# A change to a kernel

A Trainium2 kernel in raw Bass. Each change is traced through the code before it is run; then its result is given, and at the end why.

## The inputs

From the reference program:

~~~python
D_MODEL = 1024
BATCH = 1
SEQ = 128
DEPTH = 1
DEC_BATCH = 1
DEC_SEQ = 512
PAST_LEN = 128
GRID_W = 64
HEAD_DIM = 64
N_HEADS = 12
N_KV_HEADS = 4
GQA_GROUP = N_HEADS // N_KV_HEADS
ATTN_DIM = N_HEADS * HEAD_DIM
KV_DIM = N_KV_HEADS * HEAD_DIM
F_GROUPS = 4
F_HD = 64
F_DIM = F_GROUPS * F_HD
MIX_DIM = F_DIM + ATTN_DIM
IN_DIM = F_DIM + ATTN_DIM + 2 * KV_DIM
WINDOW = 128
Q_BLOCK = 128
ROPE_THETA = 10000.0
N_EXPERTS = 64
TOP_K = 8
N_EXPERT_GROUPS = 8
TOPK_GROUPS = 4
EXPERT_DIM = 256
SHARED_DIM = 256
ROUTED_SCALE = 2.5
MOE_BLOCK = 128
EPS = 1e-6
kernel_name = 'hybrid_fourier_swa_moe_diffusion_step'
_drawn_inputs = setup_inputs
def setup_inputs(seed: int = 0) -> dict:
    key = jax.random.key(seed)
    ks = jax.random.split(key, 24)
    f32 = jnp.float32
    def nrm(k, shape, scale):
        return jax.random.normal(k, shape, f32) * scale
    D = D_MODEL
    return {
        'x_prompt': nrm(ks[0], (BATCH, SEQ, D), 1.0),
        'x_sample': nrm(ks[1], (DEC_BATCH, DEC_SEQ, D), 1.0),
        'cache_k': nrm(ks[2], (DEC_BATCH, DEPTH, PAST_LEN, N_KV_HEADS, HEAD_DIM), 1.0),
        'cache_v': nrm(ks[3], (DEC_BATCH, DEPTH, PAST_LEN, N_KV_HEADS, HEAD_DIM), 1.0),
        'c': nrm(ks[4], (DEC_BATCH, D), 1.0),
        'c_ctx': nrm(ks[5], (D,), 1.0),
        'w_mod': nrm(ks[6], (DEPTH, D, 6 * D), 0.5 * D ** -0.5),
        'b_mod': nrm(ks[7], (DEPTH, 6 * D), 0.02),
        'norm1': 1.0 + nrm(ks[8], (DEPTH, D), 0.05),
        'w_in': nrm(ks[9], (DEPTH, D, IN_DIM), D ** -0.5),
        'w_fourier': nrm(ks[10], (DEPTH, F_GROUPS, F_HD, F_HD), F_HD ** -0.5),
        'sink': nrm(ks[11], (DEPTH, N_HEADS), 0.5),
        'w_out': nrm(ks[12], (DEPTH, MIX_DIM, D), MIX_DIM ** -0.5),
        'norm2': 1.0 + nrm(ks[13], (DEPTH, D), 0.05),
        'w_router': nrm(ks[14], (DEPTH, D, N_EXPERTS), D ** -0.5),
        'router_bias': nrm(ks[15], (DEPTH, N_EXPERTS), 0.01),
        'w_gate': nrm(ks[16], (DEPTH, N_EXPERTS, D, EXPERT_DIM), D ** -0.5),
        'w_up': nrm(ks[17], (DEPTH, N_EXPERTS, D, EXPERT_DIM), D ** -0.5),
        'w_down': nrm(ks[18], (DEPTH, N_EXPERTS, EXPERT_DIM, D), EXPERT_DIM ** -0.5),
        'ws_gate': nrm(ks[19], (DEPTH, D, SHARED_DIM), D ** -0.5),
        'ws_up': nrm(ks[20], (DEPTH, D, SHARED_DIM), D ** -0.5),
        'ws_down': nrm(ks[21], (DEPTH, SHARED_DIM, D), SHARED_DIM ** -0.5),
        'norm_f': 1.0 + nrm(ks[22], (D,), 0.05),
    }
def setup_inputs(seed=0):
    import zlib
    import numpy as np
    out = dict(_drawn_inputs(seed))
    spreads = {}
    factors = {'sink': 8.0}
    for name, (base, spread) in spreads.items():
        noise = np.random.default_rng([zlib.crc32(name.encode()), seed]).standard_normal(out[name].shape)
        drawn = base * np.exp(spread * noise) if base else spread * noise
        out[name] = __import__('jax').numpy.asarray(drawn.astype(out[name].dtype))
    for name, factor in factors.items():
        out[name] = (out[name] * factor).astype(out[name].dtype)
    return out
~~~

## The kernel

This version passes the check below. Parts that the changes do not touch are left out, as marked.

~~~python
from contextlib import ExitStack
import numpy as np
import concourse.bass as bass
from concourse import mybir
F32 = mybir.dt.float32
BF16 = mybir.dt.bfloat16
I32 = mybir.dt.int32
U32 = mybir.dt.uint32
ALU = mybir.AluOpType
ACT = mybir.ActivationFunctionType
AX = mybir.AxisListType.X
P = 128
D = 1024
KD = D // P
LAT = 4
T = 1 + LAT
# ... lines 17 to 22 left out
E = 64
TOPK = 8
F = 256
# ... lines 26 to 31 left out
UNITS = (5,) * 6 + (4,) * 14 + (3,) * 22 + (2,) * 22
EDGE, BEHIND, AHEAD = 8, 8, 6
def expert_order():
# ... lines 35 to 44 left out
    return tuple(order)
ORDER = expert_order()
FIRST = tuple(sum(UNITS[r] for r in ORDER[:n]) for n in range(E))
TILES = tuple((n, u) for n, r in enumerate(ORDER) for u in range(UNITS[r]))
NQ = len(TILES) // 4
LAST = tuple((FIRST[n] + UNITS[r] - 1) // 4 for n, r in enumerate(ORDER))
XOUTER, XINNER = 2, 7
XGROUPS = XOUTER * XINNER
# ... lines 53 to 59 stand in the diff
ROW = D + E
BIG = 65536.0
HIT = 1e30
C_ID, C_ONE, C_IOTA, C_VT, C_KEY, C_PERM, C_COL, C_N = 0, 128, 256, 384, 392, 456, 520, 525
D_ROPE, D_DFT, D_C64, D_S64, D_U, D_ML, D_MR, D_N = 0, 512, 768, 896, 1024, 1152, 1280, 1408
def shape_constants():
    a = np.arange(P)
    keep = np.zeros((P, C_N), np.float32)
# ... lines 68 to 88 left out
    for half, where in ((0, pos // 64), (1, pos % 64)):
# ... lines 90 to 115 left out
def build(nc, x_prompt, x_sample, cache_k, cache_v, c, c_ctx, w_mod, b_mod, norm1, w_in, w_fourier, sink,
# ... lines 117 to 119 left out
    with ctx:
        def sb(name, shape, dt=F32):
            return ctx.enter_context(nc.sbuf_tensor(name, shape, dt))
        def sem(name):
            return ctx.enter_context(nc.semaphore(name))
        h2_dram = nc.dram_tensor("h2_rows", (NTOK, ROW), F32, kind="Internal").ap()
        y_dram = nc.dram_tensor("expert_rows", (NROW, D), F32, kind="Internal").ap()
        mod_dram = nc.dram_tensor("mod_rows", (6, 2, D), F32, kind="Internal").ap()
        ring = sb("ring", [P, 4 * SLOT])
# ... lines 129 to 131 left out
        reg_b = sb("reg_b", [P, 6144])
        reg_y = sb("reg_y", [P, 2560])
        def view(reg, off, *dims):
            n = int(np.prod(dims))
            v = reg[:, off:off + n]
            if len(dims) == 2:
                v = v.rearrange("p (a b) -> p a b", a=dims[0])
            if len(dims) == 3:
                v = v.rearrange("p (a b c) -> p a b c", a=dims[0], b=dims[1])
            return v
        def slot(s):
            return s * SLOT
# ... lines 144 to 186 left out
        h2row = view(reg_y, 0, 2, D)
# ... lines 188 to 192 left out
        xg = view(reg_h, 0, 2, ROW)
        xg_t = view(reg_h, 2176, 2, KD * P)
        hh = view(reg_h, 4224, 2, F)
        sg = view(reg_p, 6144, 2, F)
        gm = view(reg_p, 6656, T, E)
# ... lines 198 to 205 stand in the diff
        h_t = view(reg_y, 2048, 2, 2 * P)
        keep = sb("keep", [P, C_N])
        ident, ones, iota = keep[:, C_ID:C_ID + P], keep[:, C_ONE:C_ONE + P], keep[:, C_IOTA:C_IOTA + P]
# ... lines 209 to 214 left out
        silu_w = view(reg_b, 5888, KD, R)
# ... lines 216 to 248 left out
        ecol = view(reg_b, 3904, NT)
        pick = view(reg_b, 4224, 2, E)
# ... lines 251 to 268 left out
        row_i = sb("row_i", [P, NT], U32)
        tok_i = sb("tok_i", [P, NT], U32)
        tokc = sb("tokc", [P, 2], U32)
        rowc = sb("rowc", [P, 2], U32)
        bank = [ctx.enter_context(nc.psum_tensor(f"bank{i}", [P, 512], F32)) for i in range(8)]
# ... lines 274 to 286 left out
        s_piece = [sem(f"mod_piece_in{i}") for i in range(8)]
# ... lines 288 to 355 left out
        s_gu = [sem(f"gate_up_slot{i}_then_rows_in") for i in range(SLOTS)]
        s_dn = [sem(f"down_slot{i}_then_rows_in") for i in range(SLOTS)]
        s_xw = sem("extra_weights_in")
# ... lines 359 to 372 left out
        s_xg = [sem(f"gathered{i}") for i in range(2)]
        s_idx = sem("pool_index_copied")
        s_pool = sem("pool_wait_passed")
        s_xt = sem("block_transposed")
        s_xa = sem("block_t_by_act")
        s_xb = sem("block_t_by_dve")
        s_g = sem("block_gate_up_done")
# ... lines 380 to 382 left out
        s_he = sem("block_h_t_ready")
        s_y = sem("block_down_done")
        s_ya = sem("block_y_by_act")
        s_yb = sem("block_y_by_dve")
        s_yo = [sem(f"scattered{i}") for i in range(2)]
        s_gc = sem("block_gates_ready")
        s_rowl = sem("last_token_row_in")
# ... lines 390 to 395 stand in the diff
        s_x3 = sem("x3_ready")
        s_fin = sem("outputs_ready")
        s_out = sem("outputs_out")
# ... lines 399 to 404 left out
        def later_piece(i):
            return pieces[i % 4], s_piece[i % 4], 16 * (i // 4 + 2)
# ... lines 407 to 410 left out
        homes = (view(ring, slot(3), SLOT), view(ring, slot(0), SLOT), view(ring, slot(1), SLOT), view(reg_p, 0, SLOT),
                 view(ring, slot(2), SLOT))
        def gate_up_in(n):
            return s_gu[n % SLOTS], 32 * (n // SLOTS + 1)
        def down_in(n):
            return s_dn[n % SLOTS], 16 * (n // SLOTS + 1)
        def at_least(eng, s, value):
            if not isinstance(value, int) or value > 0:
                eng.wait_ge(s, value)
        def w_gu(home):
            return home[:, 0:4096].rearrange("p (w k f) -> p k w f", w=2, k=KD)
        def w_dn(home):
# ... lines 423 to 449 stand in the diff
        wmod_v = w_mod[0].rearrange("(p k) n -> p k n", p=P)
        win_v = w_in[0].rearrange("(k p) n -> p k n", p=P)
        wout_f = w_out[0, 0:FD].rearrange("(k p) n -> p k n", p=P)
        wout_a = w_out[0, FD:D].rearrange("(a b g d) n -> b d a g n", a=2, b=2, g=3)
        @block.sync
        def _(sp):
            sp.dma_start(cv[:, 0, :], c_ctx.rearrange("(p k) -> p k", p=P)).then_inc(s_c, 16)
            sp.dma_start(cv[:, 1, :], c[0].rearrange("(p k) -> p k", p=P)).then_inc(s_c, 16)
            for k in range(KD):
                sp.dma_start(pieces[k], wmod_v[:, k, 0:2048]).then_inc(s_piece[k], 16)
# ... lines 460 to 482 left out
            sp.dma_start(ring[:, slot(2):slot(2) + 12 * P], dft_c).then_inc(s_ring[2], 16)
# ... lines 484 to 489 left out
            for b in range(2):
                half = slice(64 * b, 64 * b + 64)
# ... lines 492 to 505 left out
            def rows_of(w, e):
                return w[e] if isinstance(e, int) else w[bass.ds(e, 1)].rearrange("e p n -> (e p) n")
# ... lines 508 to 532 left out
            sp.wait_ge(s_xg[0], 16)
# ... lines 534 to 536 left out
            for n in range(SLOTS, E + 1):
                if n < E:
                    e[n] = sp.value_load(eid[0:1, n:n + 1], min_val=0, max_val=E - 1)
                    sp.wait_ge(s_g, LAST[n - SLOTS] + 1)
                    load_gate_up(n, e[n])
                if n > SLOTS:
                    sp.wait_ge(s_y, LAST[n - 1 - SLOTS] + 1)
                    load_down(n - 1, e[n - 1])
            sp.wait_ge(s_trip, 1)
            groups = sp.value_load(trip[0:1, 0:1], min_val=0, max_val=XGROUPS)
            with sp.Fori(0, XOUTER) as outer:
                with sp.If(outer * XINNER < groups):
                    with sp.Fori(0, XINNER) as inner:
                        i = outer * XINNER + inner
# ... lines 551 to 573 stand in the diff
                    sp.dma_start(token_rows(n), src[:, k:k + 2, :]).then_inc(rows_in(n)[0], 16)
                else:
                    sp.dma_start(token_rows(n)[:, 0, :], src[:, k, :]).then_inc(rows_in(n)[0], 16)
                    sp.dma_start(token_rows(n)[:, 1, :], src[:, k + 1, :]).then_inc(s_rowl, 16)
# ... lines 578 to 584 left out
        def _(pool):
# ... lines 586 to 607 left out
            for cond in range(2):
                pool.tensor_tensor(a2bc[:, cond, :], a2bc[:, cond, :], n2bc, ALU.mult).then_inc(s_a2, 1)
            for cond in range(2):
                pool.wait_ge(s_a2, cond + 1)
                pool.tensor_tensor(a2bc[:, cond, :], a2bc[:, cond, :], n2bc, ALU.add).then_inc(s_a2, 1)
            for t in range(T - 1):
                pool.wait_ge(s_x2, 2 * t + 2)
                pool.tensor_tensor(xs[:, t, :], xs[:, t, :], x2_tmp, ALU.add).then_inc(s_x2r, 1)
# ... lines 616 to 618 left out
            for t in range(T):
                pool.wait_ge(s_shs, t + 1)
                pool.tensor_tensor(sg_up[t], sg_up[t], up[:, t % 2, :], ALU.mult).then_inc(s_shh, 1)
            pool.wait_ge(s_tab, 1)
            for b in range(2):
                pool.tensor_copy(tokc[:, b:b + 1], tok_i[:, b:b + 1]).then_inc(s_idx, 1)
            pool.wait_ge(s_h2o[0], 48)
            pool.wait_ge(s_h2o[1], 32)
            pool.wait_ge(s_gmo, 16)
            def gather(p):
# ... lines 629 to 640 stand in the diff
                                        in_=yb[:, p, :], in_offset=None,
                                        bounds_check=NROW - 1, oob_is_err=False).then_inc(s_yo[p], 16)
            COPIES = 2 * NQ + 1
            pool.wait_ge(s_idx, 2)
            gather(0)
            gather(1)
            copies = [2]
            def next_gather(b):
                if b < NQ:
                    pool.wait_ge(s_xt, b - 1)
                    pool.wait_ge(s_gc, b - 1)
                    pool.tensor_copy(tokc[:, b % 2:b % 2 + 1], tok_i[:, b:b + 1]).then_inc(s_idx, 1)
                    copies[0] += 1
                    pool.wait_ge(s_idx, copies[0])
                    gather(b % 2)
            def next_scatter(b):
                copies[0] += 1
                scatter(b, b % 2, copies[0], scattered(b))
            next_gather(2)
# ... lines 660 to 677 stand in the diff
            groups = pool.value_load(trip[0:1, 0:1], min_val=0, max_val=XGROUPS)
            with pool.Fori(0, XOUTER) as outer:
                with pool.If(outer * XINNER < groups):
                    with pool.Fori(0, XINNER) as inner:
                        i = outer * XINNER + inner
# ... lines 683 to 696 stand in the diff
        def _(act):
            n_chain = [0]
            def link(ins):
                n_chain[0] += 1
                ins.then_inc(s_ac, 1)
                act.wait_ge(s_ac, n_chain[0])
# ... lines 703 to 707 left out
            act.activation(cw[:], cv[:], ACT.Exp, scale=-1.0).then_inc(s_cexp, 1)
# ... lines 709 to 713 left out
            def squares(first, end, count):
# ... lines 715 to 720 left out
                act.activation(rstd[:, first:end], ssq[:, first:end], ACT.Sqrt, scale=1.0 / D, bias=eps[:]).then_inc(s_std, 1)
# ... lines 722 to 724 left out
            def h1_half(t):
# ... lines 726 to 728 left out
                for k in range(4):
                    cond = min(t, 1)
                    last = act.activation(h1t[:, k, t * P:(t + 1) * P], bank[2][:, k * P:(k + 1) * P], ACT.Identity,
                                          scale=a1[:, k, cond:cond + 1], bias=sh1[:, k, cond:cond + 1])
# ... lines 733 to 870 left out
            def rows_of(t):
                act.wait_ge(s_hit, t + 1)
                if t >= 2:
                    act.wait_ge(s_tb, t - 1)
                with nc.allow_low_precision("zeros and multiples of 128 up to 5120 are exact"):
                    for k in range(TOPK):
                        last = act.activation(b_oh[t % 2][:, k, 0, :], hits[t % 2][:, k, :], ACT.Copy,
                                              scale=float((t * TOPK + k) * P - NROW))
                last.then_inc(s_ohr, 1)
# ... lines 880 to 890 left out
            def xt_half(b, p, source=bank[0]):
                act.wait_ge(s_xt, b + 1)
                act.copy(xg_t[:, p, 0:512], source[:, :]).then_inc(s_xa, 1)
            def h_t_out(cb, p):
                act.wait_ge(s_ht, cb + 1)
                act.copy(h_t[:, p, :], bank[4][:, 0:2 * P]).then_inc(s_he, 1)
            def y_half(cb, p, scattered, gate, source=5):
                act.wait_ge(s_y, cb + 1)
                at_least(act, s_yo[p], scattered)
                act.wait_ge(s_gc, cb + 1)
                act.activation(yb[:, p, 0:512], bank[source][:, :], ACT.Copy, scale=gate).then_inc(s_ya, 1)
            act.wait_ge(s_tab, 1)
            xt_half(0, 0)
            shared_h_t(3)
            shared_h_t(4)
            xt_half(1, 1)
            def silu(b, p):
                act.wait_ge(s_g, b + 1)
                at_least(act, s_h, b - 1)
# ... lines 910 to 932 stand in the diff
                with act.If(outer * XINNER < groups):
                    with act.Fori(0, XINNER) as inner:
# ... lines 935 to 945 stand in the diff
                               accum_out=ssq[:, 2 * T + t:2 * T + t + 1]).then_inc(s_ssq, 1)
                act.wait_ge(s_ssq, 3 + T + t + 1)
                act.activation(rstd[:, 2 * T + t:2 * T + t + 1], ssq[:, 2 * T + t:2 * T + t + 1], ACT.Sqrt,
                               scale=1.0 / D, bias=eps[:]).then_inc(s_std, 1)
        @block.vector
        def _(dve):
            n_chain = [0]
            def link(ins):
                n_chain[0] += 1
                ins.then_inc(s_dv, 1)
                dve.wait_ge(s_dv, n_chain[0])
# ... lines 957 to 968 left out
            def rows(q):
                dve.wait_ge(s_mpe, KD * (q + 1))
                if q:
                    dve.wait_ge(s_bias, 8 * 16)
                    dve.tensor_tensor(mod_rows[q], mod_rows[q], bank[q - 1][:, :], ALU.add).then_inc(s_mrow, 1)
# ... lines 974 to 1255 left out
            def shared_sum(t):
# ... lines 1257 to 1263 left out
                dve.tensor_tensor(xs[:, t, :], xs[:, t, :], sh_tmp, ALU.add).then_inc(s_shx, 1)
            def xt_half(b, p, source=bank[1]):
                dve.wait_ge(s_xt, b + 1)
                dve.tensor_copy(xg_t[:, p, 512:1024], source[:, :]).then_inc(s_xb, 1)
            def block_gates(b, p, expert, gate):
                dve.wait_ge(s_xt, b + 1)
                dve.scalar_tensor_tensor(pick[:, p, :], iota[:, 0:E], expert, xg[:, p, D:ROW], ALU.is_equal, ALU.mult,
                                         accum_out=gate).then_inc(s_gc, 1)
            def y_half(cb, p, scattered, gate, source=6):
                dve.wait_ge(s_y, cb + 1)
                at_least(dve, s_yo[p], scattered)
                dve.wait_ge(s_gc, cb + 1)
                dve.tensor_scalar(yb[:, p, 512:1024], bank[source][:, :], gate, None, ALU.mult).then_inc(s_yb, 1)
            shared_sum(0)
            shared_sum(1)
            def x_in(b):
                xt_half(b, b % 2, bank[xt_banks(b)[1]])
                block_gates(b, b % 2, ecol[:, b:b + 1], gate_s[:, b:b + 1])
            x_in(0)
            for t in range(2, T):
                shared_sum(t)
            x_in(1)
            def gated(b, p):
                dve.wait_ge(s_sg, b + 1)
                at_least(dve, s_ht, b - 1)
                dve.tensor_tensor(hh[:, p, :], sg[:, p, :], bank[2 + p][:, F:2 * F], ALU.mult).then_inc(s_h, 1)
# ... lines 1290 to 1318 stand in the diff
                with dve.If(outer * XINNER < groups):
                    with dve.Fori(0, XINNER) as inner:
                        i = outer * XINNER + inner
# ... lines 1322 to 1332 stand in the diff
                r = slice(2 * T + t, 2 * T + t + 1)
                dve.wait_ge(s_std, 3 + T + t + 1)
                link(dve.reciprocal(rstd[:, r], rstd[:, r]))
                dve.scalar_tensor_tensor(xs[:, t, :], xs[:, t, :], rstd[:, r], nfbc, ALU.mult, ALU.mult).then_inc(s_fin, 1)
            def first_rows(t):
# ... lines 1338 to 1352 stand in the diff
                last.then_inc(s_tq, 1)
                dve.wait_ge(s_tq, t + 1)
# ... lines 1355 to 1362 stand in the diff
                    finished(t - 1)
                joined(t)
                second_rows(t + 1)
            t = T - 1
            ahead = token_rows(4 * t)[:, 0, :]
# ... lines 1368 to 1374 stand in the diff
                last = dve.tensor_tensor(xs[:, t, cols], xs[:, t, cols], gated_sum[:, cols], ALU.add)
            last.then_inc(s_x3, 1)
            finished(T - 1)
        @block.tensor
        def _(pe):
            def xhat_t(t):
                pe.wait_ge(s_xh, t + 1)
                v = xh[:, t % 2, :].rearrange("p (k q) -> p k q", k=KD)
                for hf in range(2):
                    if t:
                        pe.wait_ge((s_h1a, s_h1b)[hf], t)
# ... lines 1386 to 1655 left out
            def gate_up(home, out, x_of, ks=range(KD)):
                w = w_gu(home)
                for k in ks:
                    last = pe.matmul(bank[out][:, :], x_of(k), w[:, k], start=(k == 0), stop=(k == KD - 1))
                return last
            def h_transposes(src):
                v = src.rearrange("p (q j) -> p j q", j=2)
                for j in range(2):
                    last = pe.transpose(bank[4][:, j * P:(j + 1) * P], v[:, j, :], ident)
                return last
            def down(home, outs, src):
                w = w_dn(home)
                for hf in range(2):
                    for j in range(2):
                        last = pe.matmul(bank[outs[hf]][:, :], src[:, j * P:(j + 1) * P], w[:, j, 512 * hf:512 * hf + 512],
                                         start=(j == 0), stop=(j == 1))
                return last
# ... lines 1673 to 1754 left out
            def block_transposes(b, p, gathered, banks=(0, 1)):
                pe.wait_ge(s_xg[p], gathered)
                v = xg[:, p, 0:D].rearrange("p (q k) -> p k q", k=KD)
                for k in range(KD):
                    last = pe.transpose(bank[banks[k // 4]][:, (k % 4) * P:(k % 4 + 1) * P], v[:, k, :], ident)
                last.then_inc(s_xt, 1)
            def x_in(b):
                if xt_banks(b)[0] == 5:
                    at_least(pe, s_ya, b - 2)
                    at_least(pe, s_yb, b - 2)
                block_transposes(b, b % 2, 16 * (b // 2 + 1), xt_banks(b))
            def block_h(cb, p):
                pe.wait_ge(s_h, cb + 1)
                at_least(pe, s_he, cb)
                h_transposes(hh[:, p, :]).then_inc(s_ht, 1)
            def block_gate_up(b):
                p = b % 2
                tiles = [n for n, u in TILES[4 * b:4 * b + 4]]
                pe.wait_ge(s_xa, b + 1)
                pe.wait_ge(s_xb, b + 1)
                at_least(pe, s_h, b - 1)
                for n in sorted(set(tiles)):
                    if FIRST[n] >= 4 * b:
                        pe.wait_ge(*gate_up_in(n))
                for k in range(KD):
                    for j, n in enumerate(tiles):
                        last = pe.matmul(bank[2 + p][R * j:R * j + R, :], xg_t[:, p, k * P + R * j:k * P + R * j + R],
                                         w_gu(homes[n % SLOTS])[:, k], start=(k == 0), stop=(k == KD - 1))
                last.then_inc(s_g, 1)
            def block_down(b):
# ... lines 1785 to 1793 stand in the diff
                    if FIRST[n] >= 4 * b:
                        pe.wait_ge(*down_in(n))
                for hf in range(2):
                    for i in range(2):
                        for j, n in enumerate(tiles):
                            last = pe.matmul(bank[y_banks(b)[hf]][R * j:R * j + R, :], h_t[:, p, i * P + R * j:i * P + R * j + R],
                                             w_dn(homes[n % SLOTS])[:, i, 512 * hf:512 * hf + 512], start=(i == 0), stop=(i == 1))
                last.then_inc(s_y, 1)
# ... lines 1802 to 1809 left out
            block_transposes(0, 0, 16)
            shared_h_t(4)
            shared_down(3)
            shared_down(4)
            pe.wait_ge(s_xa, 1)
# ... lines 1815 to 1838 stand in the diff
                    with pe.Fori(0, XINNER) as inner:
                        i = outer * XINNER + inner
# ... lines 1841 to 1873 stand in the diff
        "ws_down", "norm_f"]
_OUTS = [("y_prompt", (1, P, D)), ("y_sample", (1, LAT * P, D)), ("new_k", (1, 1, P, NKV, HD)),
# ... lines 1876 to 1891 left out
~~~

## The check

Each version is built for the chip and then run in the instruction-level simulator with its race detector on. The run must end, and the outputs must be finite and agree with the reference within bounds. A version can fail by a data race, a semaphore race, a deadlock, NaN or inf, wrong values, a read of memory that it has not written, or a refusal by the build. The simulator fills memory that was never written with NaN and refuses most reads of bytes that still belong to an earlier tile. The race detector takes semaphore waits and drains, with what follows from them, as order. Queue order serves between TensorE's matmuls and transposes, except in the row-tile case below; on another engine it does not order a compute instruction's write after an earlier compute instruction's read, whatever the distance. It also counts as data races, when nothing orders them, two engines on one PSUM bank and 32-partition quadrant, reads included; two matmuls from different row tiles of one tiling mode into one bank and quadrant; and two Pool instructions in which different Q7 cores both read or both write the same 16 partitions, the cores being counted from each operand's start partition. A wait on an engine's compute instruction covers its earlier compute instructions. Most reads of SBUF or PSUM bytes last written under another tensor's name are refused, padding included.

## Change 1, to the kernel above

~~~diff
--- before.py
+++ after.py
@@ -53,7 +53,7 @@
 XBLK = 4 * XGROUPS
 NT = NQ + XBLK
 SLOTS = 5
-RBUF = 2 * SLOTS
+RBUF = 12
 NROW = NTOK * TOPK
 SLOT = 6144
 LATER = 2 * KD
@@ -198,8 +198,9 @@
         gate_s = view(reg_p, 6976, NQ + 1)
         gate_x = reg_p[:, 6976 + NQ:6976 + NQ + 1]
         yb = view(reg_y, 0, 2, D)
-        token_hit = view(reg_b, 5120, T, P)
-        token_at = view(reg_b, 4944, T)
+        token_hit = (view(reg_b, 5120, T, P), view(reg_b, 3072, T, P))
+        token_at = view(reg_b, 4944, 2, T)
+        xt_x = xg[:, 0, 0:D]
         zeros = view(reg_b, 5120, D)
         gated_sum = view(reg_h, 0, D)
         squared = view(reg_h, D, D)
@@ -390,6 +391,9 @@
         s_du = sem("second_rows_summed_by_dve")
         s_zero = sem("zero_rows_out")
         s_kept = sem("kept_block_tokens_ready")
+        s_epe = sem("extra_block_steps_by_pe")
+        s_eact = sem("extra_block_steps_by_act")
+        s_edve = sem("extra_block_steps_by_dve")
         s_fr = sem("token_rows_read")
         s_tp = sem("token_rows_summed_by_pe")
         s_tq = sem("pe_sums_read")
@@ -423,27 +427,38 @@
             return home[:, 4096:SLOT].rearrange("p (k n) -> p k n", k=2)
         n_even, n_odd = (NQ + 1) // 2, NQ // 2
         PART = (0, 4, 2, 6)
-        ROWS_AT = tuple(slot(s) + 2048 * i for s in (0, 2, 3) for i in range(3)) + (slot(1),)
+        HOME_AT = {0: slot(3), 1: slot(0), 2: slot(1), 4: slot(2)}
+        ROWS_IN = ((4, 0), (4, 1), (4, 2), (1, 0), (1, 1), (0, 0), (0, 1), (2, 0), (2, 1), (1, 2), (0, 2), (2, 2))
+        PE_PAIRS = ((3,), (3,), (3,), (1, 3), (1, 3))
+        PE_BEFORE = tuple(sum(len(p) for p in PE_PAIRS[:t]) for t in range(T + 1))
         def token_rows(n):
-            return view(ring, ROWS_AT[n % RBUF], 2, D)
-        ROWS_BY = ((s_gu, 0), (s_gu, 1), (s_gu, 4), (s_dn, 0), (s_dn, 1), (s_dn, 4), (s_gu, 2), (s_gu, 3), (s_dn, 2), (s_dn, 3))
+            h, part = ROWS_IN[n % RBUF]
+            return view(ring, HOME_AT[h] + 2048 * part, 2, D)
         def rows_in(n):
-            by, i = ROWS_BY[n % RBUF]
-            return by[i], (32 if by is s_gu else 16) * len(range(i, E, SLOTS)) + 16 * (n // RBUF + 1)
+            i, turns = n % RBUF, 16 * (n // RBUF + 1)
+            if i < SLOTS:
+                return s_gu[i], 32 * len(range(i, E, SLOTS)) + turns
+            if i < 2 * SLOTS:
+                return s_dn[i - SLOTS], 16 * len(range(i - SLOTS, E, SLOTS)) + turns
+            return s_piece[i - 2 * SLOTS + 4], 16 + turns
+        def weights_read(n):
+            h, part = ROWS_IN[n]
+            last = LAST[max(e for e in range(E) if e % SLOTS == h)]
+            return (s_g if part < 2 else s_y), last + 1
         def freed(n):
             t, j = divmod(n, 4)
             if j == 0:
                 return s_fr, t + 1
-            if j == 2:
-                return s_du, t + 1
-            return s_tp, 2 * t + j // 2 + 1
-        KEPT = NQ - 1
+            if j in PE_PAIRS[t]:
+                return s_tp, PE_BEFORE[t] + PE_PAIRS[t].index(j) + 1
+            return s_du, t + 1
+        KEPT = NQ - 2
         def scattered(b):
             return 16 * (b // 2)
         def y_banks(b):
-            return (0, 1) if b == KEPT - 1 else (5, 6)
+            return (0, 1) if b == KEPT else (5, 6)
         def xt_banks(b):
-            return (5, 6) if b >= 2 and b % 2 == 0 else (0, 1)
+            return (5, 6) if b >= 2 and b % 2 == 0 and b < KEPT else (0, 1)
         wg_v = w_gate.rearrange("l e (p k) f -> (l e) p (k f)", p=P)
         wu_v = w_up.rearrange("l e (p k) f -> (l e) p (k f)", p=P)
         wd_v = w_down.rearrange("l e (p k) n -> (l e) p (k n)", p=P)
@@ -551,23 +566,19 @@
                         with sp.If(i < groups):
                             for j in range(4):
                                 x = sp.value_load(eid[0:1, bass.ds(i * 4 + E + j, 1)], min_val=0, max_val=E - 1)
-                                sp.wait_ge(s_y, i * 4 + NQ + j)
-                                sp.dma_start(homes[0][:, 0:2048], rows_of(wg_v, x)).then_inc(s_xw, 16)
-                                sp.dma_start(homes[0][:, 2048:4096], rows_of(wu_v, x)).then_inc(s_xw, 16)
-                                sp.dma_start(homes[0][:, 4096:SLOT], rows_of(wd_v, x)).then_inc(s_xw, 16)
+                                sp.wait_ge(s_y, KEPT)
+                                sp.wait_ge(s_epe, i * 16 + 4 * j + 1)
+                                sp.dma_start(homes[4][:, 0:2048], rows_of(wg_v, x)).then_inc(s_xw, 16)
+                                sp.dma_start(homes[4][:, 2048:4096], rows_of(wu_v, x)).then_inc(s_xw, 16)
+                                sp.dma_start(homes[4][:, 4096:SLOT], rows_of(wd_v, x)).then_inc(s_xw, 16)
             sp.wait_ge(s_y, KEPT)
             sp.wait_ge(s_yo[0], 16 * (n_even - 1))
-            sp.wait_ge(s_yo[1], groups * 64 + 16 * n_odd)
-            sp.wait_ge(s_zero, 16)
+            sp.wait_ge(s_yo[1], groups * 64 + 16 * (n_odd - 1))
+            sp.wait_ge(s_zero, 32)
             for n in range(4 * T):
                 t, j = divmod(n, 4)
-                if n == 6:
-                    sp.wait_ge(s_g, NQ)
-                if n == 8:
-                    sp.wait_ge(s_y, NQ)
-                if n >= RBUF:
-                    s, value = freed(n - RBUF)
-                    sp.wait_ge(s, value)
+                s, value = weights_read(n) if n < RBUF else freed(n - RBUF)
+                sp.wait_ge(s, value)
                 src = y_dram[t * P * TOPK:(t + 1) * P * TOPK, :].rearrange("(k p) d -> p k d", k=TOPK)
                 k = PART[j]
                 if n < 4 * T - 1:
@@ -629,12 +640,12 @@
                 pool.indirect_dma_start(out=xg[:, p, :], out_offset=None, in_=h2_dram,
                                         in_offset=bass.IndirectOffsetOnAxis(ap=tokc[:, p:p + 1], axis=0),
                                         bounds_check=NTOK - 1, oob_is_err=False).then_inc(s_xg[p], 16)
-            def scatter(cb, p, copied, earlier):
+            def scatter(cb, p, copied, earlier, by_act=None, by_dve=None):
                 at_least(pool, s_yo[p], earlier)
                 pool.sem_inc(s_pool, 1)
                 pool.tensor_copy(rowc[:, p:p + 1], row_i[:, bass.ds(cb, 1)]).then_inc(s_idx, 1)
-                pool.wait_ge(s_ya, cb + 1)
-                pool.wait_ge(s_yb, cb + 1)
+                pool.wait_ge(*(by_act or (s_ya, cb + 1)))
+                pool.wait_ge(*(by_dve or (s_yb, cb + 1)))
                 pool.wait_ge(s_idx, copied)
                 pool.sem_inc(s_pool, 1)
                 pool.indirect_dma_start(out=y_dram, out_offset=bass.IndirectOffsetOnAxis(ap=rowc[:, p:p + 1], axis=0),
@@ -660,18 +671,21 @@
             next_gather(3)
             pool.wait_ge(s_sht, T)
             pool.memset(zeros, 0.0).then_inc(s_idx, 1)
-            pool.tensor_copy(rowc[:, 0:1], row_i[:, KEPT:KEPT + 1]).then_inc(s_idx, 1)
-            copies[0] += 2
+            for b in (KEPT, KEPT + 1):
+                pool.tensor_copy(rowc[:, b % 2:b % 2 + 1], row_i[:, b:b + 1]).then_inc(s_idx, 1)
+            copies[0] += 3
             pool.wait_ge(s_idx, copies[0])
-            pool.indirect_dma_start(out=y_dram, out_offset=bass.IndirectOffsetOnAxis(ap=rowc[:, 0:1], axis=0),
-                                    in_=zeros, in_offset=None,
-                                    bounds_check=NROW - 1, oob_is_err=False).then_inc(s_zero, 16)
+            for p in range(2):
+                pool.indirect_dma_start(out=y_dram, out_offset=bass.IndirectOffsetOnAxis(ap=rowc[:, p:p + 1], axis=0),
+                                        in_=zeros, in_offset=None,
+                                        bounds_check=NROW - 1, oob_is_err=False).then_inc(s_zero, 16)
             for b in range(0, NQ, 2):
                 if b == 2:
-                    pool.wait_ge(s_zero, 16)
+                    pool.wait_ge(s_zero, 32)
                 if b:
                     next_scatter(b - 2)
-                    next_scatter(b - 1)
+                    if b - 1 < KEPT:
+                        next_scatter(b - 1)
                 next_gather(b + 4)
                 next_gather(b + 5)
             pool.wait_ge(s_trip, 1)
@@ -683,14 +697,17 @@
                         with pool.If(i < groups):
                             for j in range(4):
                                 b, done = i * 4 + NQ + j, i * 8 + COPIES + 2 * j
-                                pool.wait_ge(s_xt, b)
-                                pool.wait_ge(s_gc, b)
+                                pool.wait_ge(s_xt, KEPT + 1)
+                                pool.wait_ge(s_gc, KEPT + 1)
+                                pool.wait_ge(s_epe, i * 16 + 4 * j + 1)
+                                pool.wait_ge(s_edve, i * 16 + 4 * j + 1)
                                 pool.sem_inc(s_pool, 1)
                                 pool.tensor_copy(tokc[:, 1:2], tok_i[:, bass.ds(b, 1)]).then_inc(s_idx, 1)
                                 pool.wait_ge(s_idx, done + 1)
                                 pool.sem_inc(s_pool, 1)
                                 gather(1)
-                                scatter(b, 1, done + 2, i * 64 + 16 * (n_odd + j))
+                                scatter(b, 1, done + 2, i * 64 + 16 * (n_odd - 1 + j),
+                                        (s_eact, i * 16 + 4 * j + 5), (s_edve, i * 16 + 4 * j + 5))
             pool.wait_ge(s_xg[0], 16 * n_even)
             pool.wait_ge(s_xg[1], groups * 64 + 16 * n_odd)
         @block.scalar
@@ -910,23 +927,25 @@
                 act.activation(sg[:, p, :], bank[2 + p][:, 0:F], ACT.Silu).then_inc(s_sg, 1)
             def y_out(b):
                 y_half(b, b % 2, scattered(b), gate_s[:, b:b + 1], y_banks(b)[0])
+            act.sem_inc(s_eact, 1)
             act.wait_ge(s_shx, T)
-            for b in range(0, NQ, 2):
+            for b in range(0, KEPT - 1, 2):
                 if b:
                     y_out(b - 2)
-                if b == KEPT:
+                silu(b, 0)
+                if b:
                     y_out(b - 1)
-                silu(b, 0)
-                if b and b < KEPT:
-                    y_out(b - 1)
-                if b + 1 < NQ:
-                    silu(b + 1, 1)
+                silu(b + 1, 1)
                 h_t_out(b, 0)
-                for n in range(b + 2, min(b + 4, NQ)):
+                for n in range(b + 2, b + 4):
                     xt_half(n, n % 2, bank[xt_banks(n)[0]])
-                if b + 1 < NQ:
-                    h_t_out(b + 1, 1)
-            y_out(NQ - 1)
+                h_t_out(b + 1, 1)
+            y_out(KEPT - 3)
+            silu(KEPT - 1, 0)
+            y_out(KEPT - 2)
+            xt_half(KEPT + 1, 0, bank[xt_banks(KEPT + 1)[0]])
+            h_t_out(KEPT - 1, 0)
+            y_out(KEPT - 1)
             act.wait_ge(s_trip, 1)
             groups = act.value_load(trip[0:1, 0:1], min_val=0, max_val=XGROUPS)
             with act.Fori(0, XOUTER) as outer:
@@ -935,11 +954,23 @@
                         i = outer * XINNER + inner
                         with act.If(i < groups):
                             for j in range(4):
-                                b = i * 4 + NQ + j
-                                xt_half(b, 1)
-                                silu(b, 1)
-                                h_t_out(b, 1)
-                                y_half(b, 1, i * 64 + 16 * (n_odd + j), gate_x)
+                                act.wait_ge(s_xt, NQ)
+                                act.wait_ge(s_epe, i * 16 + 4 * j + 2)
+                                act.copy(xt_x[:, 0:512], bank[0][:, :]).then_inc(s_eact, 1)
+                                act.wait_ge(s_epe, i * 16 + 4 * j + 3)
+                                act.activation(sg[:, 0, :], bank[2][:, 0:F], ACT.Silu).then_inc(s_eact, 1)
+                                act.wait_ge(s_epe, i * 16 + 4 * j + 4)
+                                act.copy(h_t[:, 0, :], bank[4][:, 0:2 * P]).then_inc(s_eact, 1)
+                                act.wait_ge(s_epe, i * 16 + 4 * j + 5)
+                                act.wait_ge(s_yo[1], i * 64 + 16 * (n_odd - 1 + j))
+                                act.wait_ge(s_edve, i * 16 + 4 * j + 3)
+                                act.activation(yb[:, 1, 0:512], bank[5][:, :], ACT.Copy, scale=gate_x).then_inc(s_eact, 1)
+            silu(KEPT, 1)
+            silu(KEPT + 1, 0)
+            h_t_out(KEPT, 1)
+            y_half(KEPT, 1, groups * 64 + scattered(KEPT), gate_s[:, KEPT:KEPT + 1], y_banks(KEPT)[0])
+            h_t_out(KEPT + 1, 0)
+            y_out(KEPT + 1)
             for t in range(T):
                 act.wait_ge(s_x3, t + 1)
                 act.activation(squared, xs[:, t, :], ACT.Square,
@@ -1290,29 +1321,33 @@
             def y_out(b):
                 y_half(b, b % 2, scattered(b), gate_s[:, b:b + 1], y_banks(b)[1])
             def kept_tokens():
-                dve.wait_ge(s_zero, 16)
-                kept = slice(KEPT, KEPT + 1)
-                for t in range(T):
-                    last = dve.tensor_scalar(token_at[:, t:t + 1], tok_i[:, kept], float(-t * P), None, ALU.add)
+                dve.wait_ge(s_zero, 32)
+                for i in range(2):
+                    kept = slice(KEPT + i, KEPT + i + 1)
+                    for t in range(T):
+                        last = dve.tensor_scalar(token_at[:, i, t:t + 1], tok_i[:, kept], float(-t * P), None, ALU.add)
                 link(last)
-                for t in range(T):
-                    last = dve.tensor_scalar(token_hit[:, t, :], iota, token_at[:, t:t + 1], None, ALU.is_equal)
+                for i in range(2):
+                    for t in range(T):
+                        last = dve.tensor_scalar(token_hit[i][:, t, :], iota, token_at[:, i, t:t + 1], None, ALU.is_equal)
                 last.then_inc(s_kept, 1)
-            for b in range(0, NQ, 2):
+            dve.sem_inc(s_edve, 1)
+            for b in range(0, KEPT - 1, 2):
                 if b == 4:
                     kept_tokens()
                 if b:
                     y_out(b - 2)
-                if b == KEPT:
+                gated(b, 0)
+                if b:
                     y_out(b - 1)
-                gated(b, 0)
-                if b and b < KEPT:
-                    y_out(b - 1)
-                if b + 1 < NQ:
-                    gated(b + 1, 1)
-                for n in range(b + 2, min(b + 4, NQ)):
+                gated(b + 1, 1)
+                for n in range(b + 2, b + 4):
                     x_in(n)
-            y_out(NQ - 1)
+            y_out(KEPT - 3)
+            gated(KEPT - 1, 0)
+            y_out(KEPT - 2)
+            x_in(KEPT + 1)
+            y_out(KEPT - 1)
             dve.wait_ge(s_trip, 1)
             groups = dve.value_load(trip[0:1, 0:1], min_val=0, max_val=XGROUPS)
             with dve.Fori(0, XOUTER) as outer:
@@ -1322,11 +1357,18 @@
                         with dve.If(i < groups):
                             for j in range(4):
                                 b = i * 4 + NQ + j
-                                xt_half(b, 1)
-                                dve.wait_ge(s_ya, b)
-                                block_gates(b, 1, ecol[:, bass.ds(b, 1)], gate_x)
-                                gated(b, 1)
-                                y_half(b, 1, i * 64 + 16 * (n_odd + j), gate_x)
+                                dve.wait_ge(s_xt, NQ)
+                                dve.wait_ge(s_epe, i * 16 + 4 * j + 2)
+                                dve.tensor_copy(xt_x[:, 512:1024], bank[1][:, :]).then_inc(s_edve, 1)
+                                dve.wait_ge(s_eact, i * 16 + 4 * j + 1)
+                                dve.scalar_tensor_tensor(pick[:, 1, :], iota[:, 0:E], ecol[:, bass.ds(b, 1)], xg[:, 1, D:ROW],
+                                                         ALU.is_equal, ALU.mult, accum_out=gate_x).then_inc(s_edve, 1)
+                                dve.wait_ge(s_eact, i * 16 + 4 * j + 3)
+                                dve.tensor_tensor(hh[:, 0, :], sg[:, 0, :], bank[2][:, F:2 * F], ALU.mult).then_inc(s_edve, 1)
+                                dve.wait_ge(s_epe, i * 16 + 4 * j + 5)
+                                dve.wait_ge(s_yo[1], i * 64 + 16 * (n_odd - 1 + j))
+                                dve.wait_ge(s_edve, i * 16 + 4 * j + 3)
+                                dve.tensor_scalar(yb[:, 1, 512:1024], bank[6][:, :], gate_x, None, ALU.mult).then_inc(s_edve, 1)
             dve.wait_ge(s_nf, 16)
             dve.wait_ge(s_shx, T)
             def finished(t):
@@ -1338,15 +1380,23 @@
                 rows = token_rows(4 * t)
                 dve.wait_ge(*rows_in(4 * t))
                 link(dve.tensor_tensor(rows[:, 0, :], rows[:, 0, :], rows[:, 1, :], ALU.add))
+            def more_rows(t, j):
+                half, rows = token_rows(4 * t)[:, 0, :], token_rows(4 * t + j)
+                dve.wait_ge(*rows_in(4 * t + j))
+                link(dve.tensor_tensor(half, half, rows[:, 0, :], ALU.add))
+                last = dve.tensor_tensor(half, half, rows[:, 1, :], ALU.add)
+                if j == 2:
+                    last.then_inc(s_du, 1)
+                    dve.wait_ge(s_du, t + 1)
+                else:
+                    link(last)
             def second_rows(t):
-                half, rows = token_rows(4 * t)[:, 0, :], token_rows(4 * t + 2)
-                dve.wait_ge(*rows_in(4 * t + 2))
-                link(dve.tensor_tensor(half, half, rows[:, 0, :], ALU.add))
-                dve.tensor_tensor(half, half, rows[:, 1, :], ALU.add).then_inc(s_du, 1)
-                dve.wait_ge(s_du, t + 1)
+                for j in (1, 2):
+                    if j not in PE_PAIRS[t]:
+                        more_rows(t, j)
             def joined(t):
                 half = token_rows(4 * t)[:, 0, :]
-                dve.wait_ge(s_tp, 2 * t + 2)
+                dve.wait_ge(s_tp, PE_BEFORE[t + 1])
                 for hf in range(2):
                     cols = slice(512 * hf, 512 * hf + 512)
                     last = dve.tensor_tensor(half[:, cols], half[:, cols], bank[2 * (t % 2) + hf][:, :], ALU.add)
@@ -1355,8 +1405,13 @@
                 dve.tensor_tensor(gated_sum, half, g2bc[:, min(t, 1), :], ALU.mult).then_inc(s_fr, 1)
                 dve.wait_ge(s_fr, t + 1)
                 dve.tensor_tensor(xs[:, t, :], xs[:, t, :], gated_sum, ALU.add).then_inc(s_x3, 1)
+            gated(KEPT, 1)
             first_rows(0)
-            second_rows(0)
+            gated(KEPT + 1, 0)
+            more_rows(0, 1)
+            y_half(KEPT, 1, groups * 64 + scattered(KEPT), gate_s[:, KEPT:KEPT + 1], y_banks(KEPT)[1])
+            more_rows(0, 2)
+            y_out(KEPT + 1)
             for t in range(T - 1):
                 first_rows(t + 1)
                 if t:
@@ -1368,7 +1423,7 @@
             link(dve.tensor_tensor(ahead, ahead, g2bc[:, 1, :], ALU.mult))
             link(dve.tensor_tensor(xs[:, t, :], xs[:, t, :], ahead, ALU.add))
             finished(T - 2)
-            dve.wait_ge(s_tp, 2 * T)
+            dve.wait_ge(s_tp, PE_BEFORE[T])
             for hf in range(2):
                 cols = slice(512 * hf, 512 * hf + 512)
                 link(dve.tensor_tensor(gated_sum[:, cols], bank[2 * (t % 2) + hf][:, :], g2bc[:, 1, cols], ALU.mult))
@@ -1785,9 +1840,9 @@
                 p = b % 2
                 tiles = [n for n, u in TILES[4 * b:4 * b + 4]]
                 pe.wait_ge(s_he, b + 1)
-                at_least(pe, s_ya, b)
-                at_least(pe, s_yb, b)
-                if b % 2 == 0 or b == KEPT - 1:
+                at_least(pe, s_ya, min(b, KEPT))
+                at_least(pe, s_yb, min(b, KEPT))
+                if (b % 2 == 0 and b < KEPT - 1) or b == KEPT:
                     pe.wait_ge(s_xa, min(b + 3, NQ))
                     pe.wait_ge(s_xb, min(b + 3, NQ))
                 for n in sorted(set(tiles)):
@@ -1815,24 +1870,28 @@
             pe.wait_ge(s_xb, 1)
             block_transposes(1, 1, 16)
             pe.wait_ge(s_shm, T - 1)
-            for b in range(0, NQ, 2):
+            pe.sem_inc(s_epe, 1)
+            for b in range(0, KEPT - 1, 2):
                 if b:
                     block_down(b - 2)
-                if b == KEPT:
+                block_gate_up(b)
+                if b:
                     block_down(b - 1)
-                block_gate_up(b)
-                if b and b < KEPT:
-                    block_down(b - 1)
-                if b + 1 < NQ:
-                    block_gate_up(b + 1)
+                block_gate_up(b + 1)
                 block_h(b, 0)
                 if b == 0:
                     pe.wait_ge(s_shm, T)
-                for n in range(b + 2, min(b + 4, NQ)):
+                for n in range(b + 2, b + 4):
                     x_in(n)
-                if b + 1 < NQ:
-                    block_h(b + 1, 1)
-            block_down(NQ - 1)
+                block_h(b + 1, 1)
+            block_down(KEPT - 3)
+            block_gate_up(KEPT - 1)
+            block_down(KEPT - 2)
+            pe.wait_ge(s_xa, KEPT + 1)
+            pe.wait_ge(s_xb, KEPT + 1)
+            x_in(KEPT + 1)
+            block_h(KEPT - 1, 0)
+            block_down(KEPT - 1)
             groups = pe.value_load(trip[0:1, 0:1], min_val=0, max_val=XGROUPS)
             with pe.Fori(0, XOUTER) as outer:
                 with pe.If(outer * XINNER < groups):
@@ -1841,33 +1900,54 @@
                         with pe.If(i < groups):
                             for j in range(4):
                                 b = i * 4 + NQ + j
-                                block_transposes(b, 1, i * 64 + 16 * (n_odd + j + 1))
-                                pe.wait_ge(s_xa, b + 1)
-                                pe.wait_ge(s_xb, b + 1)
+                                pe.wait_ge(s_xa, NQ)
+                                pe.wait_ge(s_xb, NQ)
+                                pe.wait_ge(s_xg[1], i * 64 + 16 * (n_odd + j + 1))
+                                v = xg[:, 1, 0:D].rearrange("p (q k) -> p k q", k=KD)
+                                for k in range(KD):
+                                    last = pe.transpose(bank[k // 4][:, (k % 4) * P:(k % 4 + 1) * P], v[:, k, :], ident)
+                                last.then_inc(s_epe, 1)
+                                pe.wait_ge(s_eact, i * 16 + 4 * j + 2)
+                                pe.wait_ge(s_edve, i * 16 + 4 * j + 2)
                                 pe.wait_ge(s_xw, i * 192 + 48 * (j + 1))
-                                gate_up(homes[0], 3, lambda k: xg_t[:, 1, k * P:(k + 1) * P]).then_inc(s_g, 1)
-                                block_h(b, 1)
-                                pe.wait_ge(s_he, b + 1)
-                                pe.wait_ge(s_ya, b)
-                                pe.wait_ge(s_yb, b)
-                                down(homes[0], (5, 6), h_t[:, 1, :]).then_inc(s_y, 1)
+                                gate_up(homes[4], 2, lambda k: xt_x[:, k * P:(k + 1) * P]).then_inc(s_epe, 1)
+                                pe.wait_ge(s_edve, i * 16 + 4 * j + 4)
+                                pe.wait_ge(s_eact, i * 16 + 4 * j + 1)
+                                h_transposes(hh[:, 0, :]).then_inc(s_epe, 1)
+                                pe.wait_ge(s_eact, i * 16 + 4 * j + 4)
+                                pe.wait_ge(s_ya, KEPT)
+                                pe.wait_ge(s_yb, KEPT)
+                                pe.wait_ge(s_eact, i * 16 + 4 * j + 1)
+                                pe.wait_ge(s_edve, i * 16 + 4 * j + 1)
+                                down(homes[4], (5, 6), h_t[:, 0, :]).then_inc(s_epe, 1)
+            block_gate_up(KEPT)
+            block_gate_up(KEPT + 1)
+            block_h(KEPT, 1)
+            block_down(KEPT)
+            block_h(KEPT + 1, 0)
+            block_down(KEPT + 1)
             pe.wait_ge(s_kept, 1)
-            pe.wait_ge(s_ya, NQ)
-            pe.wait_ge(s_yb, NQ)
+            pe.wait_ge(s_ya, KEPT + 1)
+            pe.wait_ge(s_yb, KEPT + 1)
             for t in range(T):
                 if t >= 2:
                     pe.wait_ge(s_tq, t - 1)
-                for hf in range(2):
-                    pe.matmul(bank[2 * (t % 2) + hf][:, :], token_hit[:, t, :], yb[:, 0, 512 * hf:512 * hf + 512], start=True, stop=False)
-                for i in range(2):
-                    n = 4 * t + 1 + 2 * i
+                for i, p in ((0, 1), (1, 0)):
+                    if t == 0 and i:
+                        pe.wait_ge(s_ya, NQ)
+                        pe.wait_ge(s_yb, NQ)
+                    for hf in range(2):
+                        pe.matmul(bank[2 * (t % 2) + hf][:, :], token_hit[i][:, t, :], yb[:, p, 512 * hf:512 * hf + 512],
+                                  start=(i == 0), stop=False)
+                for j in PE_PAIRS[t]:
+                    n = 4 * t + j
                     pe.wait_ge(*rows_in(n))
                     for k in range(2):
                         if n == 4 * T - 1 and k == 1:
                             pe.wait_ge(s_rowl, 16)
                         for hf in range(2):
                             last = pe.matmul(bank[2 * (t % 2) + hf][:, :], ident, token_rows(n)[:, k, 512 * hf:512 * hf + 512],
-                                             start=False, stop=(i == 1 and k == 1))
+                                             start=False, stop=(j == 3 and k == 1))
                     last.then_inc(s_tp, 1)
 _INS = ["x_prompt", "x_sample", "cache_k", "cache_v", "c", "c_ctx", "w_mod", "b_mod", "norm1", "w_in", "w_fourier",
         "sink", "w_out", "norm2", "w_router", "router_bias", "w_gate", "w_up", "w_down", "ws_gate", "ws_up",
~~~

### Trace

1. Hunks in order.
- `RBUF = 12`.
- `token_hit` becomes two views (`reg_b` 5120 and 3072), `token_at` grows to 10 columns, and `xt_x` aliases `xg[:, 0]`.
- Three new semaphores: `s_epe`, `s_eact`, `s_edve`.
- `ROWS_IN`, `rows_in`, `weights_read` and `freed` are rewritten. `KEPT = NQ - 2`; `y_banks` and `xt_banks` move with it.
- SP: extra weights go to `homes[4]`; row loads wait on `weights_read`. The guards `if n == 6: sp.wait_ge(s_g, NQ)` and `if n == 8: sp.wait_ge(s_y, NQ)` are removed.
- Pool: two zero scatters, last ordinary scatter dropped, extra scatters wait on the new semaphores.
- Act, DVE, PE: blocks `KEPT` and `KEPT + 1` finish after the extra loop, which uses bank 2, `hh[:, 0]`, `sg[:, 0]`, `h_t[:, 0]`, `xt_x`.
- DVE and PE: final row sums split by `PE_PAIRS`; two kept blocks enter by `token_hit`.

2. Constants. The units sum to 30 + 56 + 66 + 44 = 196, so NQ = 49, KEPT = 47, n_even = 25, n_odd = 24. The main loop runs b = 0..44; 46 and the transposes of 48 follow; 47 and 48 end after the extra blocks.

3. Do Pool's counts agree? Gather copies are 49, scatter copies 0..46 are 47, and the memset plus two row copies are 3: 99 = `2 * NQ + 1`. `s_yo[0]` ends at 24 × 16 = 384 = `16 * (n_even - 1)`. `s_yo[1]` ends at 23 × 16 plus 64 per group, which SP and `y_half(KEPT, ...)` both wait for. `s_zero` reaches 32 and every wait asks for the full 32. The counts hold.

4. Can the tail of the main loop deadlock? PE runs down 44, gate-up 46, down 45, waits `s_xa` 48, `x_in(48)`, h 46, down 46. Act runs `y_out(44)`, `silu(46)`, `y_out(45)`, `xt_half(48)`, `h_t_out(46)`, `y_out(46)`; `xt_half(47)` ended its loop at b = 44. DVE follows the same order. Each wait names work earlier in the other queue. Banks 0 and 1 for block 48 are freed by `s_xa`/`s_xb` 48. No cycle.

5. Is the extra block ordered? Per block each new semaphore rises by 4 from its initial 1.
- `xt_x`: act and DVE wait `s_xt` 49, so block 48 has left `xg[:, 0]`, then `s_epe` +2, which follows the previous gate-up on PE.
- `gate_x`: DVE's rewrite follows the transposes, which follow the gather, which waits `s_edve` 4j+1; act's read is covered by `s_eact` 4j+1.
- Bank 2: silu before DVE by `s_eact` 4j+3; the next gate-up comes after PE waited `s_edve` 4j+4.
- Bank 4: the next `h_transposes` waits `s_eact` 4j+1.
- Banks 5 and 6: `s_ya`, `s_yb` 47, then the 4j+1 counts.

These close.

6. Is `homes[4]` free for the extra weights? Its last expert is position 59. Positions 60..63 have at least 2 tiles each, so `FIRST[60]` ≤ 188 and `LAST[59]` ≤ 46. `sp.wait_ge(s_y, KEPT)` means block 46's down is done. It is free. SP's earlier waits reach at most 47 of `s_g` and `s_y`, so trips start before block 47.

7. Do the row loads respect the memory they overwrite? n = 0, 1, 2 go into home 4; n = 3, 4 into home 1 after `s_g` passes `LAST[61]`; parts 2 wait for `s_y`. Parts 0 and 1 end at column 4096, exactly the gate and up bytes. The bytes are protected.

8. Are the semaphores of the row loads protected too? The memory home and the semaphore do not go together: n = 0..4 signal `s_gu[n]`, n = 5..9 signal `s_dn[n - 5]`. Yet the same semaphores carry the last weights. Expert 63 has `down_in(63)` = (`s_dn[3]`, 16 × 13 = 208), and its 13 loads (3, 8, ..., 63) bring exactly 208. Row load n = 8 also adds 16 to `s_dn[3]`. Before it, SP waits `weights_read(8)`: `ROWS_IN[8]` = (2, 1), part 1, so `s_g` at `LAST[62] + 1`.

With `UNITS` at least 2, `FIRST[63]` ≤ 194, so that is at most `s_g` 49: gate-up of block 48, no down. If expert 63 has at most 4 units, `FIRST[63]` ≥ 192, so `if FIRST[n] >= 4 * b: pe.wait_ge(*down_in(n))` is met in `block_down(KEPT + 1)`, PE's last block. SP's n = 8 waits for nothing from there: n < RBUF never uses `freed`, and the earlier loads ask at most `s_y` 47.

9. Can the wait then be met wrongly? With 12 down loads landed, `s_dn[3]` is 192; row load 8 brings 16, making 208, and PE may read the weights of expert 63 before they land. The Trainium skill's DMA page says DMAs on one queue are not ordered in completion, and that two in flight sharing one semaphore can satisfy a wait meant for one. Does another line wait for that weight load first? Its printed completion wait is this one on PE. The body of `load_down` is left out; the SP lines after it show no wait on `s_dn`.

10. Is it only this one? Expert 63's gate and up wait for `s_gu[3]` 416 in block 48, while row load 3 signals `s_gu[3]` after `s_g` at `LAST[61] + 1` ≤ 48. For experts 60 and 62, row loads 0 and 2 signal `s_gu[0]` and `s_gu[2]` as soon as home 4 is free, around `s_y` 47, when PE's waits in blocks 47 and 48 may still lie ahead, depending on the omitted `expert_order`. The removed guards held `s_gu[2]`, `s_gu[3]` behind `s_g` 49 and `s_dn[2]`, `s_dn[3]` behind `s_y` 49; `weights_read` replaces only the memory side.

If expert 63 had 5 units, `FIRST[63]` = 191 and its down wait would be in block 47; row load 8 then waits `s_g` at `LAST[62] + 1` = 48, still before that down. The finding on `s_dn[3]` does not depend on the order.

11. Remaining places. `s_piece[4]` and `[5]` for n = 10, 11 expect 32 after one 16: consistent with `later_piece` using only 0..3. `PE_BEFORE` = 0, 1, 2, 3, 5, 7; `freed(0..3)` at t = 0 gives `s_fr` 1, `s_du` 1, `s_du` 1, `s_tp` 1, all supplied. In the final sums `start=(i == 0)` begins both banks and yb slot 1 is waited by `s_ya` 48, slot 0 by 49. Who held `reg_b` 3072..3711 and 4949..4953 is in omitted lines.

12. Weighing. Order in memory, counts and banks hold in the printed lines. The one clear fault is a semaphore shared by late weight loads and early row loads, with `block_down`'s wait on `s_dn[3]` at 208 open to either increment; earlier ones on `s_gu` are likely as well. An order-based detector should report this whatever the timing, before any value could differ. The forecast is a semaphore race; the main uncertainty is the omitted body of `load_down`.

Verdict before the run: it fails with a semaphore race (chance of passing: 12 in 100).

### Result

The version failed with a semaphore race.

~~~text
SemaphoreRace: SP (I-1451) increments semaphore 198:gate_up_slot2_then_rows_in from 416 to 432 and is not ordered after PE (I-10662)'s wait for it >= 416, which can be met by SP (I-1270) (incremented it to 400), SP (I-1271) (incremented it to 416) and also by SP (I-1271) (incremented it to 416) and this update: on hardware the wait may pass after either.
~~~

## Trying a fix

Step 10 found this: row load 2 lifts `s_gu[2]` from 416 to 432 (I-1451) while PE's wait for expert 62 at 416 (I-10662) may lie ahead. Each first-turn row load must follow the landing of the weight loads that share its semaphore; `s_dn[3]` from step 8 needs the same.

~~~diff
--- before.py
+++ after.py
@@ -578,4 +578,7 @@
             for n in range(4 * T):
                 t, j = divmod(n, 4)
+                if n < RBUF:
+                    landed, count = rows_in(n)
+                    sp.wait_ge(landed, count - 16)
                 s, value = weights_read(n) if n < RBUF else freed(n - RBUF)
                 sp.wait_ge(s, value)
~~~

`count - 16` is 416 or 384 for `s_gu`, 208 or 192 for `s_dn` and 16 for `s_piece`: all that earlier loads bring. The row increment then follows every increment PE's wait counted. SP issued those weight loads earlier, so no cycle arises. Loads from 12 on follow `freed`, hence the earlier consumer's wait. The remaining risk is a second fault hidden so far, likely in the omitted owners of `reg_b` 3072 or in the long tail. Chance of passing: 77 in 100.

The patched version passed the check.

The run confirms that the patch clears the reported race and that the check finds no second fault; the patched version was not run on a chip. The word "must" before the patch is too strict: a row load ordered after the last wait for the weights on its semaphore would be safe too. The try also rests on left-out lines, the bodies of `load_gate_up` and `load_down` and the later uses of `s_piece`. The message shows the 416 of `s_gu[2]`, and the passing run shows that the other counts are reached. It cures the fault: each of the first twelve row loads is now sent after the earlier loads on its semaphore have landed. The one loop also covers `s_dn[3]`, though no run tested that alone. It gives up sending a row load while a weight load on its semaphore is in flight; the early row loads stay.

## Why change 1 failed

The deciding rule is the one for a wait for at least a count: an uncounted increment that could stand in for a counted one must be ordered after the wait or after the increments it counted. The Trainium skill's DMA page gives the ground: two in-flight DMAs sharing a semaphore can pass it early. Before the change the guard on `s_g` held the row load that signals `s_gu[2]`, then n = 6; the new `rows_in` gives `s_gu[2]` to n = 2, which that guard did not hold. A chip could multiply unlanded weights, though the weight loads are issued earlier (not run).

The trace in hindsight. The forecast was right. Step 10 reached the reported pair; step 12 had ranked `s_dn[3]`, found in step 8, first as the clear case. The deciding steps 8 and 10 hold on recount: the 13 loads and the 208 they bring, and the guards at 49. The order in `expert_order` is left out, and step 10 said so; the message settles it for expert 62: its wait is not ordered before row load 2. The run reported nothing on `s_dn[3]`; the patched version orders it by the same line.

To carry over. When late loads reuse a semaphore that earlier weight loads counted on, check that the new load is issued only after the consumer's last wait on that semaphore, or after every increment that wait counts has landed; a wait that merely frees the destination memory may guard a different home.
